# A change to a kernel

A Trainium2 kernel in raw Bass. Each change is traced through the code before it is run; then its result is given, and at the end why.

## The inputs

From the reference program:

~~~python
D_MODEL = 1024
BATCH = 1
SEQ = 256
DEPTH = 4
HEAD_DIM = 64
N_HEADS = D_MODEL // HEAD_DIM
D_FF = 2816
NORM_EPS = 1e-6
N_MIXERS = 3
REL_BUCKETS = 32
REL_MAX_DIST = 1024
QBLK = 128
A_KV_HEADS = 2
A_WINDOW = 128
B_KV_GROUPS = 4
CMP_LEN = 32
CMP_STRIDE = 16
CMP_HIDDEN = 256
SLC_BLK = 64
SLC_TOPK = 16
B_WINDOW = 512
B_QCHUNK = 128
MOBA_BLK = 256
MOBA_TOPK = 3
MOBA_QCHUNK = 64
NEG = -1e30
TINY = 1e-30
A_IN = N_HEADS * HEAD_DIM + 2 * A_KV_HEADS * HEAD_DIM
B_IN = N_HEADS * HEAD_DIM + 6 * B_KV_GROUPS * HEAD_DIM + 3 * N_HEADS
C_IN = 3 * N_HEADS * HEAD_DIM
N_A_LAYERS = (DEPTH + 2) // 3
N_B_LAYERS = (DEPTH + 1) // 3
N_C_LAYERS = DEPTH // 3
DEPTH_2 = 1
GRID_W = 64
N_Q_HEADS = 8
N_KV_HEADS = 2
GQA_GROUP = N_Q_HEADS // N_KV_HEADS
ATTN_W = N_Q_HEADS * HEAD_DIM
KV_W = N_KV_HEADS * HEAD_DIM
Q_BLOCK = 128
ROPE_THETA = 10000.0
SSD_HEAD_DIM = 64
SSD_HEADS = 8
SSD_W = SSD_HEADS * SSD_HEAD_DIM
SSD_GROUPS = 2
HEADS_PER_GROUP = SSD_HEADS // SSD_GROUPS
def setup_inputs(seed=0):
    out = dict(first_inputs(seed))
    for name, value in second_inputs(seed + 1).items():
        if name != "x":
            out[name + "_2"] = value
    return out
def setup_inputs(seed=0):
    import zlib
    import numpy as np
    out = dict(_drawn_inputs(seed))
    spreads = {}
    factors = {'norm_mix_w_2': 8.0,
     'b_gate_2': 8.0,
     'q_norm_w_2': 8.0,
     'k_norm_w_2': 8.0,
     'conv_b_2': 8.0,
     'dt_bias_2': 3.019,
     'd_skip_2': 81.421,
     'ssd_norm_w_2': 8.0,
     'norm_ffn_w_2': 7.272,
     'b_router_group_2': 8.0,
     'b_router_expert_2': 33.271}
    for name, (base, spread) in spreads.items():
        noise = np.random.default_rng([zlib.crc32(name.encode()), seed]).standard_normal(out[name].shape)
        drawn = base * np.exp(spread * noise) if base else spread * noise
        out[name] = __import__('jax').numpy.asarray(drawn.astype(out[name].dtype))
    for name, factor in factors.items():
        out[name] = (out[name] * factor).astype(out[name].dtype)
    return out
~~~

## The kernel

This version passes the check below. Parts that the changes do not touch are left out, as marked.

~~~python
from contextlib import ExitStack
import numpy as np
import concourse.bass as bass
from concourse import mybir
F32 = mybir.dt.float32
F32R = mybir.dt.float32r
I32 = mybir.dt.int32
ALU = mybir.AluOpType
ACT = mybir.ActivationFunctionType
AX = mybir.AxisListType.X
P = 128
SEQ = 256
NT = SEQ // P
D = 1024
KT = D // P
HD = 64
# ... lines 17 to 32 left out
N_CMP = 15
CMP_STRIDE = 16
CMP_LEN = 32
CMP_ROW_TILES = CMP_LEN * HD // P
G_B = 4
# ... lines 38 to 53 left out
SLOTS = 5 * P
# ... lines 55 to 103 left out
        blocks.append(dict(kind="ffn", layer=i, sub=0))
        blocks.append(dict(kind="ABCA"[i], layer=i, j=i // 3))
        blocks.append(dict(kind="ffn", layer=i, sub=1))
    blocks.append(dict(kind="H"))
    blocks.append(dict(kind="moe"))
    return blocks if which is None else [blocks[i] for i in which]
def expert_units():
    slots, units = [], []
# ... lines 112 to 114 left out
        slots.append(dict(n=n, pos=pos, e=j // 2, h=j % 2))
        tiles = (0, 1) if pos == 0 else (pos + 1,)
        for T in tiles:
# ... lines 118 to 126 left out
        self.kind = kind
        self.tiles = 4 if kind == "H" else 8
        self.gqa = kind != "C"
        self.quads = list(range(self.tiles // 2))
# ... lines 131 to 138 left out
        self.raw0, self.raw1, self.raw2, self.slots_used = \
# ... lines 140 to 161 left out
        self.scores, self.sbias, self.smax, self.sexp, self.coef, self.psc = \
            some("scores sbias smax sexp coef psc")
        self.pT, self.pT_sb, self.oPV, self.oT_sb = \
            some("pT pT_sb oPV oT_sb")
        self.cmp_small, self.z2, self.gelu, self.chidT_ps = \
            some("cmp_small z2 gelu chidT_ps")
        self.chidT, self.kcb_ps, self.kcb, self.s_cmp, self.cmp_arg, self.cmp_exp = \
# ... lines 169 to 196 left out
class Program:
    def __init__(self, nc, ins, out, blocks, ctx):
        self.nc, self.ins, self.out, self.blocks = nc, ins, out, blocks
# ... lines 200 to 264 left out
        self.zc = mix("cmp_tokens", [P, 2, G_B, SEQ])
        self.z2 = mix("cmp_blocks", [P, 2, CMP_ROW_TILES, G_B * N_CMP])
        self.chid = mix("cmp_hidden", [P, 2, SEQ])
        self.chidT = mix("cmp_hiddenT", [P, 2, 2, G_B * N_CMP])
        self.kcb = mix("cmp_keysT", [P, G_B * N_CMP])
        self.vcb = mix("cmp_values", [P, G_B, HD])
        self.cw2 = mix("cmp_w2", [P, 2, 2, HD])
# ... lines 272 to 369 left out
        self.psum = self.ctx.enter_context(nc.psum_tensor("psum_all", [P, 8, 512], F32))
# ... lines 371 to 378 left out
        self.sem = Semaphores(self.nc, self.ctx)
        self.sem_raw = [self.sem.raw0, self.sem.raw1, self.sem.raw2]
        self.chain = {"act": 0, "dve": 0, "pool": 0}
    def plan(self):
        ins = self.ins
# ... lines 384 to 387 left out
        for n, b in enumerate(self.blocks):
# ... lines 389 to 408 left out
            else:
# ... lines 410 to 417 left out
                for f, load in enumerate(b["loads"]):
                    last = max((q for q, it in enumerate(b["items"]) if it["fill"] == f), default=None)
# ... lines 420 to 448 left out
    def mixer_layout(self, b):
        ins, kind = self.ins, b["kind"]
        loads, items = [], []
        def cols(w, *ranges):
            loads.append(("cols", w, ranges))
            return len(loads) - 1
        def T(f, c0, dst, **kw):
            items.append(dict(form="T", fill=f, c0=c0, dst=dst, **kw))
        def N(f, c0, n, dsts, **kw):
            for a in range(NT):
                items.append(dict(form="N", fill=f, a=a, c0=c0, n=n, dst=dsts[a], **kw))
        def Q(f, r):
            T(f, 128 * (r % 4), self.qT[:, r, :])
        if kind == "A":
            w = ins["a_w_in"][b["j"]]
            kv = cols(w, (1024, 256))
            qs = [cols(w, (512 * c, 512)) for c in range(2)]
            T(kv, 0, None, both=0)
            Q(qs[0], 0)
            N(kv, 128, 128, [self.v[:, a, 0:128] for a in range(NT)])
            for r in range(1, 8):
                Q(qs[r // 4], r)
            b["ahead"] = 6
            b["steps"] = [[6], [7], [8], [9], [10]]
            b["need_qk"] = [4, 6, 8, 10]
            b["need_v"] = [[2, 3]] * 4
            b["wo_step"] = 6
            wo = ins["a_w_out"][b["j"]]
# ... lines 477 to 507 stand in the diff
            vs, qs, ks = [], [], []
            vs.append(cols(w, (2 * D, 512)))
            for c in range(2):
                qs.append(cols(w, (512 * c, 512)))
                ks.append(cols(w, (D + 512 * c, 512)))
            vs.append(cols(w, (2 * D + 512, 512)))
            def K(r):
                T(ks[r // 4], 128 * (r % 4), self.kT[:, r, :])
            def V(c, a):
                items.append(dict(form="N", fill=vs[c], a=a, c0=0, n=512, dst=self.v[:, a, 512 * c:512 * c + 512]))
            Q(qs[0], 0), K(0), V(0, 0), V(0, 1), Q(qs[0], 1), K(1), Q(qs[0], 2)
            K(2), Q(qs[0], 3), K(3), Q(qs[1], 4), K(4), Q(qs[1], 5), K(5), V(1, 0)
            Q(qs[1], 6), K(6), Q(qs[1], 7), K(7), V(1, 1)
            b["ahead"] = 7
            b["steps"] = [[7, 8], [9, 10], [11, 12], [13, 14], [15, 16], [17, 18], [19]]
            b["need_qk"] = [5, 9, 13, 18]
            b["need_v"] = [[2, 3]] * 2 + [[14, 19]] * 2
            b["wo_step"] = 7
            wo = ins["c_w_out"][0]
        else:
            w = ins["w_in_2"][0]
            c0 = H_QK + 128 + SSD_W
            f = cols(w, (c0, 4 * P))
            for t in range(4):
                T(f, t * P, None)
            f = cols(w, (c0 + 4 * P, 2 * P + 2 * SSD_H))
            for t in range(2):
                T(f, t * P, None)
            N(f, 2 * P, 2 * SSD_H, [self.dt[:, a, :] for a in range(NT)])
            f = cols(w, (H_QK, 128 + SSD_W))
            N(f, 128, SSD_W, [self.z[:, a, :] for a in range(NT)], silu=True)
            N(f, 0, 128, [self.v[:, a, 0:128] for a in range(NT)])
            f = cols(w, (0, H_QK))
# ... lines 541 to 557 left out
        sem = self.sem.chain_dve if name == "dve" else self.sem.chain_act
# ... lines 559 to 567 left out
def stream_weights(K, sp):
    ins = K.ins
# ... lines 570 to 594 left out
    for b in K.blocks:
        n0 = b["fill0"]
        if b["kind"] == "ffn":
            w_in, w_out = ffn_weights(b)
            for i in range(RING):
# ... lines 600 to 603 left out
                if n == 0:
                    for dst, src in parts[:2]:
                        sp.dma_start(dst[:, :, 0:P], src[:, :, 0:P]).then_inc(K.sem.raw_first, 16)
                    for j, (dst, src) in enumerate(parts[:2]):
                        sp.dma_start(dst[:, :, P:], src[:, :, P:]).then_inc(K.sem_raw[j], 16)
                    dst, src = parts[2]
                    sp.dma_start(dst, src).then_inc(K.sem_raw[2], 16)
                    continue
                for j, (dst, src) in enumerate(parts):
                    wait_landed(j, n)
                    sp.dma_start(dst, src).then_inc(K.sem_raw[j], 16)
# ... lines 615 to 618 left out
            with sp.Fori(RING + up, NPAIR + up) as j1:
# ... lines 620 to 624 left out
                dst = K.raw[:, bass.ds(slot, 1), :].rearrange("p a s -> p (a s)")
# ... lines 626 to 629 left out
                for j, (dst, src) in enumerate(parts):
                    sp.wait_ge(K.sem_raw[j], landed)
                    sp.dma_start(dst, src).then_inc(K.sem_raw[j], 16)
        elif b["kind"] == "moe":
            w1 = ins["w1_2"][0].rearrange("e (k p) f -> e p k f", p=P)
# ... lines 635 to 638 left out
            for s in b["slots"]:
# ... lines 640 to 651 left out
                for j, (dst, src) in enumerate(parts):
                    wait_landed(j, n)
                    sp.dma_start(dst, src).then_inc(K.sem_raw[j], 16)
        else:
            if b["kind"] == "H":
                sp_hybrid_tables(K, sp, b)
            for f, load in enumerate(b["loads"]):
                n = n0 + f
                wait_free(n)
                for j, (dst, src) in enumerate(mixer_parts(K, load, slot_view(n % RING))):
                    wait_landed(j, n)
                    sp.dma_start(dst, src).then_inc(K.sem_raw[j], 16)
# ... lines 664 to 678 left out
def store_x(K, sp):
    out = K.out[0].rearrange("(a p) d -> p a d", p=P)
    for h, a in x_order(None):
        cols = slice(h * 512, (h + 1) * 512)
        sp.wait_ge(K.sem.x_right if h else K.sem.x_left, 2 * (len(K.blocks) - 1) + a + 1)
        sp.dma_start(out[:, a, cols], K.x[:, a, cols]).then_inc(K.sem.out_done, 16)
# ... lines 685 to 696 left out
def dve_rstd(K, dve, dst, ss, inv_n, factor=1.0):
# ... lines 698 to 760 left out
    K.nc.vector.scalar_tensor_tensor(out=K.xs[:, a, half(h)], in0=y_half(K, h, a),
                                     scalar=root_d * (0.5 if b["kind"] == "ffn" else 1.0), in1=K.gain[1][:, half(h)],
                                     op0=ALU.mult, op1=ALU.mult).then_inc(K.sem.y_scaled, 1)
def dve_add_left(K, dve, b, a, first):
    cols = slice(0, P) if first else slice(P, 512)
# ... lines 766 to 768 left out
    K.nc.vector.scalar_tensor_tensor(out=x, in0=K.xs[:, a, cols], scalar=K.st[:, POST_R + a:POST_R + a + 1],
                                     in1=x, op0=ALU.mult, op1=ALU.add)\
        .then_inc(K.sem.x_first if first else K.sem.x_left, 1)
# ... lines 772 to 775 left out
    K.nc.vector.scalar_tensor_tensor(out=x, in0=K.xs[:, a, half(1)], scalar=K.st[:, POST_R + a:POST_R + a + 1],
                                     in1=x, op0=ALU.mult, op1=ALU.add).then_inc(K.sem.x_right, 1)
# ... lines 778 to 812 left out
    K.nc.vector.scalar_tensor_tensor(out=K.hT_lo[:, k, :], in0=turned_k(K, k), scalar=g,
                                     in1=K.hT_hi[:, k, :].bitcast(F32), op0=ALU.mult, op1=ALU.subtract)\
# ... lines 815 to 835 left out
def act_into_turned(K, act, prev, b):
# ... lines 837 to 842 left out
    if prev is None:
        act.wait_ge(K.sem.raw_first, 32)
        K.nc.scalar.activation(K.gu_hi[:, 0, :, :], raw_gu(K, F0 % RING, 0), ACT.Copy).then_inc(K.sem.gu_hi, 1)
# ... lines 846 to 868 left out
    K.nc.scalar.activation(K.r2_bc[:, :], K.psum[:, 4, 0:SEQ], ACT.Copy).then_inc(K.sem.r2_bc, 1)
# ... lines 870 to 874 left out
def keep_clock(K, count, bank=7):
# ... lines 876 to 901 left out
        ins = K.nc.tensor.matmul(K.psum[:, 4, a * P:(a + 1) * P],
                                 K.st[:, PRE_R + a:PRE_R + a + 1].to_broadcast([P, P]), K.ident,
                                 start=True, stop=True)
# ... lines 905 to 922 left out
def act_split_gu(K, act, t, slot, landed):
    act.wait_ge(K.sem_raw[0], landed)
    act.wait_ge(K.sem_raw[1], landed)
    K.nc.scalar.activation(K.gu_hi[:, t, :, :], raw_gu(K, slot, t), ACT.Copy).then_inc(K.sem.gu_hi, 1)
def act_split_dn(K, act, t, slot, landed, dn_free):
# ... lines 928 to 930 left out
    K.nc.scalar.activation(K.dn_hi[:, t, :], raw_dn(K, slot, t), ACT.Copy).then_inc(K.sem.dn_hi, 1)
# ... lines 932 to 939 left out
def act_ffn(K, act, b):
# ... lines 941 to 945 left out
    def silu(t, done, free, first=False):
        gate, up = (0, 2) if first else (4 + 2 * t, 5 + 2 * t)
# ... lines 948 to 950 left out
        nc.scalar.activation(K.cross[:, 0, :], K.psum[:, gate, SEQ:], ACT.Copy).then_inc(K.sem.gate_cross, 1)
# ... lines 952 to 954 left out
        nc.scalar.activation(K.cross[:, 1, :], K.psum[:, up, SEQ:], ACT.Copy).then_inc(K.sem.up_cross, 1)
# ... lines 956 to 976 left out
    last = b["pairs"] - 1
    after = K.blocks[n + 1] if n + 1 < len(K.blocks) else None
# ... lines 979 to 988 left out
def dve_ffn(K, dve, b):
# ... lines 990 to 994 left out
    def times_up(t, done, first=False):
        gate, up = (K.psum[:, 0, 0:SEQ], K.psum[:, 2, 0:SEQ]) if first else \
            (K.psum[:, 4 + 2 * t, 0:SEQ], K.psum[:, 5 + 2 * t, 0:SEQ])
        dve.wait_ge(K.sem.gate_cross, done)
        nc.vector.tensor_tensor(K.sg[:, t, :], gate, K.cross[:, 0, :], ALU.add).then_inc(K.sem.gate_sum, 1)
# ... lines 1000 to 1028 left out
    last = b["pairs"] - 1
# ... lines 1030 to 1032 left out
    after = K.blocks[b["n"] + 1] if b["n"] + 1 < len(K.blocks) else None
# ... lines 1034 to 1057 left out
def pe_ffn(K, pe, b):
# ... lines 1059 to 1103 left out
    def down(t, lo_done, first=False, last=False):
# ... lines 1105 to 1129 left out
    down(1, T0 + b["tiles"], last=True)
    pe.wait_ge(K.sem.y_done, 4 * (b["n"] + 1))
    pe.nop().then_inc(K.sem.down_done, 1)
def wait_evac(K, eng, b, q):
    it = b["items"][q]
    eng.wait_ge(K.sem.evac_act if it["by"] == "act" else K.sem.evac_dve, it["ev"])
def units_of(b):
# ... lines 1137 to 1152 stand in the diff
    nc, att, units, items = K.nc, b["attn"], b["units"], b["items"]
    U0, S0, Q0, turn = b["unit0"], b["sunit0"], b["out0"], b["t"]
    landed = set()
    def wait_fill(f):
        slot, here = K.fill_of(b, f)
        if f not in landed:
            for j in range(3):
                pe.wait_ge(K.sem_raw[j], here)
            landed.add(f)
        return slot
    def product(q, k):
        it, bank = items[q], item_bank(q)
        slot = wait_fill(it["fill"])
        (_, total), = b["loads"][it["fill"]][2]
        w = K.raw[:, slot, 0:KT * total].rearrange("p (k f) -> p k f", k=KT)
        if it["form"] == "T":
            return nc.tensor.matmul(K.psum[:, bank, 0:SEQ], w[:, k, it["c0"]:it["c0"] + P], K.hT[:, k, :],
                                    start=k == 0, stop=k == KT - 1)
        a, n = it["a"], it["n"]
        return nc.tensor.matmul(K.psum[:, bank, 0:n], K.hT[:, k, a * P:(a + 1) * P], w[:, k, it["c0"]:it["c0"] + n],
                                start=k == 0, stop=k == KT - 1)
    def project(q):
        if q >= 3:
            wait_evac(K, pe, b, q - 2)
        for k in range(KT):
            ins = product(q, k)
        ins.then_inc(K.sem.proj, 1)
    def scores(x):
        if x["a"] == 0:
            wait_evac(K, pe, b, b["need_qk"][4 * x["stage"] + x["quad"]])
        if x["si"]:
            pe.wait_ge(K.sem.sbias, S0 + x["si"])
        for t in range(2):
            for half in range(2):
                hs = slice(half * HD, (half + 1) * HD)
                ins = nc.tensor.matmul(K.psum[:, half, t * SEQ:t * SEQ + x["nk"]],
                                       K.qT[hs, 2 * x["quad"] + t, x["a"] * P:(x["a"] + 1) * P],
                                       K.kT[hs, att.ktile(x["quad"], t, x["s"]), 0:x["nk"]],
                                       start=True, stop=True)
        ins.then_inc(K.sem.scores, 1)
    def transposes(x):
        u, h0 = x["u"], 4 * x["quad"]
# ... lines 1195 to 1201 left out
        else:
            pe.wait_ge(K.sem.psc, S0 + x["si"] + 1)
# ... lines 1204 to 1208 left out
    def values(x):
        u, quad = x["u"], x["quad"]
        pe.wait_ge(K.sem.pT_sb, U0 + u + 1)
        if u >= 2:
            pe.wait_ge(K.sem.oT_sb, Q0 + u - 1)
        if x["si"] is not None:
            wait_evac(K, pe, b, b["need_v"][4 * x["stage"] + quad][x["a"]])
        bank, nj = 6 + u % 2, x["nk"] // P
        for half in range(2):
# ... lines 1218 to 1241 left out
    def output_first(g):
        a, half = first_half[g]
        if g == 0:
            pe.wait_ge(K.sem.oT_sb, b["outs"] - 4)
            wait_evac(K, pe, b, len(items) - 1)
            wait_evac(K, pe, b, len(items) - 2)
        if g == 2:
            pe.wait_ge(K.sem.sbias, S0 + len(scored_units(b)))
        ins = output(0, a, half)
# ... lines 1251 to 1262 left out
                ins.then_inc(K.sem.proj, 1)
    pe_rstd_rows(K, pe, b)
    for q in range(2, b["ahead"]):
# ... lines 1266 to 1273 stand in the diff
            project(q)
        if b["kind"] == "B":
            pe_compress(K, pe, b, j - b["cmp_step"])
        if j >= b["wo_step"] and done < 4:
            output_first(done)
            done += 1
        if j >= 2:
            values(units[j - 2])
# ... lines 1282 to 1289 stand in the diff
    nc, kind, units, items = K.nc, b["kind"], b["units"], b["items"]
    U0, S0, Q0 = b["unit0"], b["sunit0"], b["out0"]
    scored = scored_units(b)
    def evacuate_turned(q):
        it, bank = items[q], item_bank(q)
        if it["form"] != "T":
            return
        dve.wait_ge(K.sem.proj, b["item0"] + q + 1)
        if it.get("zc") is not None:
            kv, c = it["zc"]
            for h in range(2):
                src, r2 = K.psum[h * HD:(h + 1) * HD, bank, 0:SEQ], K.r2_bc[h * HD:(h + 1) * HD, :]
                nc.vector.tensor_tensor(K.zc[0:HD, kv, 2 * c + h, :], src, r2, ALU.mult)
                ins = nc.vector.tensor_tensor(K.zc[HD:P, kv, 2 * c + h, 0:SEQ - 1], src[:, 1:SEQ], r2[:, 1:SEQ],
                                              ALU.mult)
        elif it.get("both") is not None:
            for h in range(2):
                for to in range(2):
                    ins = nc.vector.tensor_tensor(K.kT[to * HD:(to + 1) * HD, it["both"] + h, :],
                                                  K.psum[h * HD:(h + 1) * HD, bank, 0:SEQ],
                                                  K.r2_bc[h * HD:(h + 1) * HD, :], ALU.mult)
        else:
            ins = nc.vector.tensor_tensor(it["dst"], K.psum[:, bank, 0:SEQ], K.r2_bc[:, :], ALU.mult)
        ins.then_inc(K.sem.evac_dve, 1)
    def biased(x):
        i, nk, hs = x["si"], x["nk"], slice(4 * x["quad"], 4 * x["quad"] + 4)
        src = K.psum[:, 0:2, :].rearrange("p b (h k) -> p (b h) k", h=2)[:, :, 0:nk]
        dst = K.SQ(x)
        dve.wait_ge(K.sem.scores, S0 + i + 1)
        if i >= 4:
            dve.wait_ge(K.sem.pT, U0 + scored[i - 4]["u"] + 1)
        if kind == "A" and x["a"] == 1:
            nc.vector.scalar_tensor_tensor(out=dst[:, :, 0:P], in0=src[:, :, 0:P], scalar=SCALE,
                                           in1=K.biasA[:, hs, :], op0=ALU.mult, op1=ALU.add)
            nc.vector.scalar_tensor_tensor(out=dst[:, :, P:], in0=src[:, :, P:], scalar=SCALE,
                                           in1=K.bias[:, hs, P:], op0=ALU.mult, op1=ALU.add)\
                .then_inc(K.sem.sbias, 1)
        else:
            nc.vector.scalar_tensor_tensor(out=dst, in0=src, scalar=SCALE, in1=K.bias[:, hs, SEQ - nk:],
                                           op0=ALU.mult, op1=ALU.add).then_inc(K.sem.sbias, 1)
        dve.wait_ge(K.sem.sbias, S0 + i + 1)
        m = K.am[:, i % RINGS, :]
        K.link(dve, "dve", nc.vector.tensor_reduce(out=m, in_=dst, axis=AX, op=ALU.max))
        if kind == "A":
            K.link(dve, "dve", nc.vector.tensor_tensor(m, m, K.sink[:, b["j"], hs], ALU.max))
            K.link(dve, "dve", nc.vector.tensor_tensor(K.se[:, i % RINGS, :], K.sink[:, b["j"], hs], m, ALU.subtract))
        nc.vector.tensor_scalar(m, m, -1.0, None, ALU.mult).then_inc(K.sem.smax, 1)
    def coefficients(x):
        i = x["si"]
        dve.wait_ge(K.sem.sexp, S0 + i + 1)
        d, co = K.den[:, i % RINGS, :], K.coef[:, i % RINGS, :]
        if kind == "A":
            K.link(dve, "dve", nc.vector.tensor_tensor(d, d, K.se[:, i % RINGS, :], ALU.add))
        K.link(dve, "dve", nc.vector.tensor_scalar(d, d, TINY, None, ALU.max))
        if kind == "B":
            h0 = 4 * x["quad"]
            gate = K.bgate[:, x["a"], 3 * h0:3 * h0 + 12].rearrange("p (t h c) -> p h t c", t=2, c=3)
            K.link(dve, "dve", nc.vector.reciprocal(d, d))
            nc.vector.tensor_tensor(co.rearrange("p (h t) -> p h t", h=2), d.rearrange("p (h t) -> p h t", h=2),
                                    gate[:, :, :, 1 + x["s"]], ALU.mult).then_inc(K.sem.coef, 1)
        else:
            nc.vector.reciprocal(co, d).then_inc(K.sem.coef, 1)
    def copy_out(x):
# ... lines 1353 to 1360 stand in the diff
        ins.then_inc(K.sem.oT_sb, 1)
    dve.wait_ge(K.sem.r2_bc, b["t"] + 1)
    for q in range(b["ahead"]):
        evacuate_turned(q)
    dve.wait_ge(K.sem.bias_turned, len(bias_chunks(K)))
# ... lines 1366 to 1375 stand in the diff
            dve_compress(K, dve, b, j - b["cmp_step"])
        if j >= 2:
            copy_out(units[j - 2])
def act_mixer(K, act, b):
    nc, kind, units, items = K.nc, b["kind"], b["units"], b["items"]
    U0, S0 = b["unit0"], b["sunit0"]
    scored = scored_units(b)
    def evacuate_tokens(q):
        it = items[q]
        if it["form"] != "N":
            return
        act.wait_ge(K.sem.proj, b["item0"] + q + 1)
        r2 = K.st[:, PRE_R + it["a"]:PRE_R + it["a"] + 1]
        nc.scalar.activation(it["dst"], K.psum[:, item_bank(q), 0:it["n"]], ACT.Sigmoid if it.get("gate") else ACT.Copy,
                             scale=r2).then_inc(K.sem.evac_act, 1)
    def exps(x):
        i = x["si"]
        act.wait_ge(K.sem.smax, S0 + i + 1)
        for r in range(4):
            s = K.SQ(x)[:, r, 0:x["nk"]]
            ins = nc.scalar.activation(s, s, ACT.Exp, bias=K.am[:, i % RINGS, r:r + 1],
                                       accum_out=K.den[:, i % RINGS, r:r + 1])
        if kind == "A":
            ins = nc.scalar.activation(K.se[:, i % RINGS, :], K.se[:, i % RINGS, :], ACT.Exp)
        ins.then_inc(K.sem.sexp, 1)
    def copy_pT(x):
# ... lines 1402 to 1405 left out
        if x["si"] is None:
            ins = nc.scalar.activation(K.PT[0:N_CMP, u % 2, 0, :], K.psum[0:N_CMP, 4, :], ACT.Copy)
        else:
            nj = x["nk"] // P
            ins = nc.scalar.activation(K.PT[:, u % 2, 0:nj, :], K.psum[:, 4:4 + nj, :], ACT.Copy)
        ins.then_inc(K.sem.pT_sb, 1)
    for q in range(b["ahead"]):
        evacuate_tokens(q)
# ... lines 1414 to 1421 stand in the diff
            act_compress(K, act, b, j - b["cmp_step"])
    act.wait_ge(K.sem.oT_sb, b["outs"])
def pool_mixer(K, pool, b):
    S0 = b["sunit0"]
    for x in scored_units(b):
        pool.wait_ge(K.sem.coef, S0 + x["si"] + 1)
        s = K.SQ(x)
        K.nc.gpsimd.tensor_tensor(s, s, K.coef[:, x["si"] % RINGS, :].unsqueeze(2).to_broadcast([P, 4, x["nk"]]),
# ... lines 1430 to 1442 left out
def act_bias(K, act):
    for i, chunk in enumerate(bias_chunks(K)):
        act.wait_ge(K.sem.bias_product, i + 1)
        K.nc.scalar.activation(chunk, K.psum[:, 4 + i % 2, :], ACT.Copy).then_inc(K.sem.bias_turned, 1)
def pool_compress_loads(K, pool, b):
    nc, ins = K.nc, K.ins
    if b["n"]:
        pool.wait_ge(K.sem.y_done, 4 * b["n"])
    with nc.allow_non_contiguous_dma(reason="position table, 2048 elements"):
        for kv in range(2):
            nc.gpsimd.dma_start(K.cpos[:, kv, :], ins["b_cmp_pos"][0, kv].rearrange("(l t) d -> (t d) l", t=2))\
                .then_inc(K.sem.cmp_small, 16)
    for kv in range(2):
        nc.gpsimd.dma_start(K.cw2[:, kv, :, :], ins["b_cmp_w2"][0, kv].rearrange("(j p) d -> p j d", p=P))\
            .then_inc(K.sem.cmp_small, 16)
def dve_compress(K, dve, b, step):
    nc = K.nc
    def link(i):
        K.link(dve, "dve", i)
    def wide(x):
# ... lines 1463 to 1469 stand in the diff
            pos = K.cpos[:, kv, :].unsqueeze(2).unsqueeze(3).to_broadcast([P, CMP_ROW_TILES, G_B, N_CMP])
            nc.vector.tensor_tensor(K.z2[:, kv, :, :].rearrange("p l (g n) -> p l g n", g=G_B), src, pos, ALU.add)\
                .then_inc(K.sem.z2, 1)
# ... lines 1473 to 1483 stand in the diff
        for a in range(NT):
            pc, m = K.pc[:, a, :, :], K.cs[:, 2 * a, :]
# ... lines 1486 to 1492 stand in the diff
            nc.vector.tensor_tensor(pc, pc, wide(m), ALU.subtract).then_inc(K.sem.cmp_arg, 1)
    if step == 5:
        for a in range(NT):
            pc, d = K.pc[:, a, :, :], K.cs[:, 2 * a + 1, :]
            ok = K.cst[:, C_CMPOK + a * N_CMP:C_CMPOK + (a + 1) * N_CMP].unsqueeze(1).to_broadcast([P, NH, N_CMP])
# ... lines 1498 to 1502 left out
            gate = K.bgate[:, a, :].rearrange("p (q t h c) -> p q h t c", q=4, t=2, c=3)[:, :, :, :, 0]
            dq = d.rearrange("p (q h t) -> p q h t", q=4, h=2)
            link(nc.vector.tensor_tensor(dq, dq, gate, ALU.mult))
            nc.vector.tensor_tensor(pc, pc, wide(d), ALU.mult).then_inc(K.sem.pc, 1)
def act_compress(K, act, b, step):
    nc = K.nc
# ... lines 1509 to 1515 stand in the diff
            pc = K.pc[:, a, :, :]
            nc.scalar.activation(pc, pc, ACT.Exp).then_inc(K.sem.cmp_exp, 1)
def pe_compress(K, pe, b, step):
    nc, M = K.nc, G_B * N_CMP
    if step in (0, 1):
        kv = step
        slot, landed = K.fill_of(b, b["w1_fill"] + kv)
# ... lines 1523 to 1552 stand in the diff
    if step == 4:
        pe.wait_ge(K.sem.kcb, 1)
        for a in range(NT):
# ... lines 1556 to 1562 stand in the diff
def sp_hybrid_tables(K, sp, b):
    nc, ins = K.nc, K.ins
    if b["n"]:
        sp.wait_ge(K.sem.y_done, 4 * (b["n"] - 1))
# ... lines 1567 to 1572 left out
    for dst, src in ((K.dtb[:, :], ins["dt_bias_2"]), (K.alog[:, :], ins["a_log_2"])):
        sp.dma_start(dst, src.rearrange("o r h -> o (r h)").to_broadcast([P, 2 * SSD_H])).then_inc(K.sem.h_small, 16)
    for dst, src, n in ((K.dskip[:, :], ins["d_skip_2"], SSD_H), (K.qkw[:, 0, :], ins["q_norm_w_2"], HD),
                        (K.qkw[:, 1, :], ins["k_norm_w_2"], HD), (K.ssdw[:, :], ins["ssd_norm_w_2"], SSD_W)):
        sp.dma_start(dst, src.to_broadcast([P, n])).then_inc(K.sem.h_small, 16)
# ... lines 1578 to 1581 left out
    K.nc.gpsimd.dma_start(K.bgrow[:, :], K.ins["b_gate_2"][0:1, :]).then_inc(K.sem.h_bias_row, 16)
H_SMALL = 16 * (CONV_T + 1 + 2 + 4)
SSD_PARTS = ((0, 0, 0, SEQ), (1, 0, 0, P), (0, 1, P, SEQ), (1, 1, 0, SEQ))
TRI = C_TRI - C_FIRST
HEAD_ITEMS = ((14, 15), (16,), (), (17,), (), (18,), (), (19,))
UNIT_ITEMS = ((20,), (21,), (22,), (23,), (), ())
def hybrid_bank(q):
    return (0, 2, 3, 1, 5)[q] if q < 5 else item_bank(q)
def products_masked(K, n, g):
    return K.cb[:, g, n // 2, :] if n in (0, 3) else K.cb_part[:, g, n - 1, :]
def mixed(K, n, h):
    return K.mm[:, h % 2, n // 2, :] if n in (0, 3) else K.mm_part[:, h % 2, n - 1, :]
def tri(K, way, jt, i0=0, i1=SEQ):
    o = TRI + (way * NT + jt) * SEQ
    return K.c2[:, o + i0:o + i1]
def pair_of_banks(K, bank):
    return K.psum[:, bank:bank + 2, :].rearrange("p h n -> p (h n)")
def scores_of(K, x):
    return (K.S01 if x["si"] < 2 else K.Sx)[:, x["si"] % 2, :, :]
def pe_hybrid(K, pe, b):
    nc, att, units, items = K.nc, b["attn"], b["units"], b["items"]
    U0, S0, Q0, turn = b["unit0"], b["sunit0"], b["out0"], b["t"]
# ... lines 1604 to 1611 left out
    def product(q, k):
        it, bank = items[q], hybrid_bank(q)
        slot = wait_fill(it["fill"])
# ... lines 1615 to 1681 left out
    def turn_qk():
# ... lines 1683 to 1685 left out
        for t in range(5):
            for a in range(NT):
                bank, o = (0, 0) if t == 4 else (4 + t // 2, t % 2 * SEQ)
# ... lines 1689 to 1691 left out
    def scores(x):
        if x["u"] == 0:
            pe.wait_ge(K.sem.h_qT, 1)
            pe.wait_ge(K.sem.h_kT, 1)
        else:
            pe.wait_ge(K.sem.sbias, S0 + x["si"])
        for t in range(2):
            for half in range(2):
                hs = slice(half * HD, (half + 1) * HD)
                ins = nc.tensor.matmul(K.psum[:, half, t * SEQ:(t + 1) * SEQ],
                                       K.qT[hs, 2 * x["quad"] + t, x["a"] * P:(x["a"] + 1) * P],
                                       K.kT[hs, att.ktile(x["quad"], t, 0), :], start=True, stop=True)
        ins.then_inc(K.sem.scores, 1)
# ... lines 1705 to 1714 left out
    def values(x):
# ... lines 1716 to 1720 left out
        if u >= 2:
            pe.wait_ge(K.sem.oT_sb, Q0 + u - 1)
        for half in range(2):
# ... lines 1724 to 1798 left out
    pe.wait_ge(K.sem.oT_sb, b["outs"])
    wait_evac(K, pe, b, len(items) - 1)
    wait_evac(K, pe, b, len(items) - 2)
# ... lines 1802 to 1817 left out
def dve_hybrid(K, dve, b):
    nc, units, items = K.nc, b["units"], b["items"]
# ... lines 1820 to 1909 left out
    def scaled(x):
        i = x["si"]
        src = K.psum[:, 0:2, :].rearrange("p b (h k) -> p (b h) k", h=2)
        dve.wait_ge(K.sem.scores, S0 + i + 1)
# ... lines 1914 to 1918 left out
    def coefficients(x):
        i = x["si"]
        dve.wait_ge(K.sem.sexp, S0 + i + 1)
        d, co = K.den[:, i % RINGS, :], K.coef[:, i % RINGS, :]
        link(nc.vector.tensor_scalar(d, d, TINY, None, ALU.max))
        nc.vector.reciprocal(co, d).then_inc(K.sem.coef, 1)
    def copy_out(x):
        dve.wait_ge(K.sem.oPV, U0 + x["u"] + 1)
        nc.vector.tensor_copy(K.oT[:, 2 * x["quad"]:2 * x["quad"] + 2, x["a"] * P:(x["a"] + 1) * P],
                              K.psum[:, 6 + x["u"] % 2, 0:2 * P].rearrange("p (t s) -> p t s", t=2))\
            .then_inc(K.sem.oT_sb, 1)
# ... lines 1930 to 2017 left out
def act_hybrid(K, act, b):
    nc, units, items = K.nc, b["units"], b["items"]
    U0, S0 = b["unit0"], b["sunit0"]
    def evacuate_tokens(q):
        it = items[q]
        act.wait_ge(K.sem.proj, b["item0"] + q + 1)
        nc.scalar.activation(it["dst"], K.psum[:, hybrid_bank(q), 0:it["n"]], ACT.Silu if it.get("silu") else ACT.Copy,
                             scale=K.st[:, PRE_R + it["a"]:PRE_R + it["a"] + 1]).then_inc(K.sem.evac_act, 1)
# ... lines 2026 to 2034 left out
    def exps(x):
        i = x["si"]
        act.wait_ge(K.sem.smax, S0 + i + 1)
        for r in range(4):
            s = scores_of(K, x)[:, r, :]
            ins = nc.scalar.activation(s, s, ACT.Exp, bias=K.am[:, i % RINGS, r:r + 1],
                                       accum_out=K.den[:, i % RINGS, r:r + 1])
        ins.then_inc(K.sem.sexp, 1)
    def copy_pT(x):
# ... lines 2044 to 2047 left out
        nc.scalar.activation(K.PT[:, u % 2, :, :], K.psum[:, 4:6, :], ACT.Copy).then_inc(K.sem.pT_sb, 1)
# ... lines 2049 to 2062 left out
    nc.scalar.activation(K.xtok[:, :, :], K.psum[:, 6:8, :], ACT.Copy).then_inc(K.sem.h_xtok, 1)
# ... lines 2064 to 2084 left out
    nc.scalar.activation(K.qT[:, 0:4, :], K.psum[:, 4:6, :], ACT.Copy).then_inc(K.sem.h_qT, 1)
# ... lines 2086 to 2096 left out
    wait_evac(K, act, b, len(items) - 1)
    for part in range(2):
        for a in range(NT):
            g = K.gates[:, a, part * D:(part + 1) * D]
            nc.scalar.activation(g, g, ACT.Sigmoid).then_inc(K.sem.h_zs, 1)
    for a in range(NT):
        act.wait_ge(K.sem.h_mT_ps, a + 1)
        nc.scalar.activation(K.hT[:, 0:4, a * P:(a + 1) * P], K.psum[:, 4 + 2 * a, :].rearrange("p (k s) -> p k s", s=P),
                             ACT.Copy).then_inc(K.sem.h_mT_act, 1)
def pool_hybrid(K, pool, b):
    S0 = b["sunit0"]
    for x in b["units"]:
        pool.wait_ge(K.sem.coef, S0 + x["si"] + 1)
        s = scores_of(K, x)
        K.nc.gpsimd.tensor_tensor(s, s, K.coef[:, x["si"] % RINGS, :].unsqueeze(2).to_broadcast([P, 4, SEQ]),
                                  ALU.mult).then_inc(K.sem.psc, 1)
E_LOADS = 7 * 16
def pool_router_loads(K, pool, b):
    nc, ins = K.nc, K.ins
# ... lines 2116 to 2140 left out
def pe_route(K, pe, b):
# ... lines 2142 to 2167 left out
    for big in (True, False):
        for k in range(KT):
            if k >= 4:
                pe.wait_ge(K.sem.e_h_lo, k - 3 if big else k + 1)
            cols = slice(0, SEQ) if big else slice(SEQ, SLOTS)
# ... lines 2173 to 2177 left out
def act_route(K, act, b):
# ... lines 2179 to 2181 left out
    for k in range(4):
        act.wait_ge(K.sem.x_tr, KT * b["t"] + (k | 1) + 1)
        nc.scalar.activation(K.hT[:, k, :], turned_x(K, k), ACT.Copy, scale=gain_col(K, b, k)).then_inc(K.sem.e_turn_act, 1)
    act_x_square(K, act, b, 1, 0)
    act_x_square(K, act, b, 1, 1)
    for a in range(NT):
        nc.scalar.activation(K.xg_hi[:, a, :], K.x[:, a, :], ACT.Copy).then_inc(K.sem.e_x_hi, 1)
# ... lines 2189 to 2227 left out
        ins = nc.vector.tensor_tensor(hot, tmp, wide(t1), ALU.is_equal)
# ... lines 2229 to 2307 left out
def act_hi_expert(K, act, b, n, t, free=None):
# ... lines 2309 to 2322 left out
def act_experts(K, act, b):
    nc, T0, units, F0 = K.nc, b["tile0"], b["units"], b["fill0"]
    last_slot = len(b["slots"]) - 1
    def hidden_high(x):
# ... lines 2327 to 2330 left out
        nc.scalar.activation(K.hid_hi[:, u % 2, :], K.psum[:, 6 + u % 2, 0:SEQ], ACT.Copy).then_inc(K.sem.hid_hi, 1)
# ... lines 2332 to 2342 left out
    for x in units:
# ... lines 2344 to 2353 left out
        gate, _ = gate_up_bank(K, u)
        nc.scalar.activation(K.sg[:, u % 2, :], gate, ACT.Silu,
                             scale=K.ws[:, x["T"], 4:5]).then_inc(K.sem.silu, 1)
# ... lines 2357 to 2365 left out
def dve_experts(K, dve, b):
    nc, T0, units, F0 = K.nc, b["tile0"], b["units"], b["fill0"]
# ... lines 2368 to 2383 left out
        for T in range(SLOTS // P):
            nc.vector.tensor_scalar(K.back[:, T, :], K.psum[:, 4, 0:SEQ], K.pidx[:, T:T + 1], None, ALU.is_equal)\
                .then_inc(K.sem.e_back, 1)
    for x in units:
        u, n = x["u"], x["n"]
        if u:
            before = units[u - 1]
# ... lines 2391 to 2417 left out
def pe_experts(K, pe, b):
    nc, T0, units = K.nc, b["tile0"], b["units"]
    order = [x["T"] for x in units if x["last"]]
# ... lines 2421 to 2439 left out
            ins = nc.tensor.matmul(out, tokens(x["T"], k)[0], weight(K.ge_lo, k), start=False, stop=k == KT - 1)
# ... lines 2441 to 2447 left out
    def down(x):
        u, T = x["u"], x["T"]
        pe.wait_ge(K.sem.hid_lo, T0 + u + 1)
        pe.wait_ge(K.sem.dn_hi, T0 + 2 * x["n"] + 2)
        if x["first"] and T > 2:
            pe.wait_ge(K.sem.e_y_lo, 2 * (order.index(T - 1) + 1))
# ... lines 2454 to 2464 left out
    def scatter(T):
        pe.wait_ge(K.sem.e_y_lo, 2 * (order.index(max(T, 1)) + 1))
# ... lines 2467 to 2476 left out
    for T in range(4):
# ... lines 2478 to 2503 left out
        for T in range(4):
# ... lines 2505 to 2508 left out
    for T in range(4):
# ... lines 2510 to 2544 left out
def pe_start_rest(K, pe):
    rows = KT * len(K.gain_rows)
# ... lines 2547 to 2565 left out
def dve_start_rest(K, dve):
    rows = KT * len(K.gain_rows)
    dve.wait_ge(K.sem.gains_ps, 2)
    K.nc.vector.tensor_copy(K.gcol[:, KT:rows], K.psum[:, 3, KT:rows]).then_inc(K.sem.gcol, 1)
# ... lines 2570 to 2582 left out
        K = Program(nc, ins, out, blocks, ctx)
# ... lines 2584 to 2689 left out
~~~

## The check

Each version is built for the chip and then run in the instruction-level simulator with its race detector on. The run must end, and the outputs must be finite and agree with the reference within bounds. A version can fail by a data race, a semaphore race, a deadlock, NaN or inf, wrong values, a read of memory that it has not written, or a refusal by the build. The simulator fills memory that was never written with NaN and refuses most reads of bytes that still belong to an earlier tile.

## Change 1, to the kernel above

~~~diff
--- before.py
+++ after.py
@@ -477,31 +477,36 @@
         elif kind == "B":
             w = ins["b_w_in"][0]
             win = cols(w, (2048, 560))
-            qs = [cols(w, (512 * c, 512)) for c in range(2)]
+            qs = [cols(w, (0, 512))]
+            kvc = cols(w, (1024, 512))
+            qs.append(cols(w, (512, 512)))
+            b["w1_fill"] = len(loads)
+            for kv in range(2):
+                loads.append(("rows", ins["b_cmp_w1"][0, kv], 0, CMP_ROW_TILES))
             slc = cols(w, (1536, 512))
-            kvc = cols(w, (1024, 512))
             T(win, 0, None, both=4)
             Q(qs[0], 0)
             N(win, 512, 48, [self.bgate[:, a, :] for a in range(NT)], gate=True)
             N(win, 256, 256, [self.v[:, a, 256:512] for a in range(NT)])
             T(win, 128, None, both=6)
-            for r in range(1, 8):
+            for r in range(1, 6):
                 Q(qs[r // 4], r)
+            for c in range(2):
+                T(kvc, 128 * c, None, zc=(0, c))
+            for r in range(6, 8):
+                Q(qs[r // 4], r)
+            for c in range(2):
+                T(kvc, 256 + 128 * c, None, zc=(1, c))
             T(slc, 0, None, both=0)
+            N(slc, 256, 256, [self.v[:, a, 0:256] for a in range(NT)])
             T(slc, 128, None, both=2)
-            N(slc, 256, 256, [self.v[:, a, 0:256] for a in range(NT)])
-            for kv in range(2):
-                for c in range(2):
-                    T(kvc, 256 * kv + 128 * c, None, zc=(kv, c))
             b["ahead"] = 9
-            b["steps"] = [[9], [10], [11], [12], [13], [14], [15, 16], [17, 18], [19, 20], [21]]
-            b["need_qk"] = [7, 9, 11, 13, 14, 14, 15, 15]
-            b["need_v"] = [[4, 5]] * 4 + [[16, 17]] * 4
-            b["cmp_step"] = 10
+            b["steps"] = [[9], [10], [11], [12, 13], [14], [15], [16, 17], [18], [19], [20], [21]]
+            b["need_qk"] = [7, 9, 11, 15, 18, 18, 21, 21]
+            b["need_v"] = [[4, 5]] * 4 + [[19, 20]] * 4
+            b["zc_last"] = 17
+            b["cmp_step"] = 8
             b["wo_step"] = 22
-            b["w1_fill"] = len(loads)
-            for kv in range(2):
-                loads.append(("rows", ins["b_cmp_w1"][0, kv], 0, CMP_ROW_TILES))
             wo = ins["b_w_out"][0]
         elif kind == "C":
             w = ins["c_w_in"][0]
@@ -1137,16 +1142,27 @@
     att, units, si = b["attn"], [], 0
     if b["kind"] == "H":
         order = [(a, quad, 0) for a in range(NT) for quad in att.quads]
+    elif b["kind"] == "B":
+        order = [(a, quad, 1) for quad in att.quads for a in range(NT)]
+        local = [(a, quad, 0) for quad in att.quads for a in range(NT)]
+        short = [(a, quad, 2) for quad in (0, 1) for a in range(NT)] + [(a, quad, 2) for a in range(NT) for quad in (2, 3)]
+        order += local[:6] + short[:2] + local[6:7] + short[2:4] + local[7:] + short[4:]
     else:
-        order = [(a, quad, s) for s in ((1, 0, 2) if b["kind"] == "B" else (0,)) for quad in att.quads for a in range(NT)]
+        order = [(a, quad, 0) for quad in att.quads for a in range(NT)]
+    before = {}
     for u, (a, quad, s) in enumerate(order):
         scored = s < 2
-        units.append(dict(a=a, quad=quad, s=s, si=si if scored else None, q=u, u=u, stage=u // 8, first=True, last=True,
+        units.append(dict(a=a, quad=quad, s=s, si=si if scored else None, q=u, u=u,
+                          stage=(1, 0, 2)[s] if b["kind"] == "B" else 0, adds_to=before.get((a, quad)),
                           nk=N_CMP if not scored else SEQ if b["kind"] == "H" else P * (a + 1)))
+        before[a, quad] = u
         si += scored
     return units
 def scored_units(b):
     return [u for u in b["units"] if u["si"] is not None]
+def scored_in_step(b, j):
+    scored = scored_units(b)
+    return scored[j] if 0 <= j < len(scored) else None
 def item_bank(q):
     return 0 if q == 0 else 2 if q % 2 else 3
 def pe_mixer(K, pe, b):
@@ -1266,8 +1282,8 @@
         project(q)
     done = 0
     for j in range(len(units) + 2):
-        if j < len(units) and units[j]["si"] is not None:
-            scores(units[j])
+        if scored_in_step(b, j):
+            scores(scored_in_step(b, j))
         if j >= 2:
             transposes(units[j - 2])
         for q in b["steps"][j] if j < len(b["steps"]) else ():
@@ -1282,8 +1298,8 @@
     while done < 4:
         output_first(done)
         done += 1
-    pe.wait_ge(K.sem.oT_sb, b["outs"])
     for a in range(NT):
+        pe.wait_ge(K.sem.oT_sb, Q0 + 1 + max(x["u"] for x in units if x["a"] == a))
         for half in range(2):
             output(1, a, half).then_inc(K.sem.y_done, 1)
 def dve_mixer(K, dve, b):
@@ -1353,8 +1369,8 @@
         dve.wait_ge(K.sem.oPV, U0 + x["u"] + 1)
         dst = K.oT[:, 2 * x["quad"]:2 * x["quad"] + 2, x["a"] * P:(x["a"] + 1) * P]
         src = K.psum[:, 6 + x["u"] % 2, 0:2 * P].rearrange("p (t s) -> p t s", t=2)
-        if x["stage"]:
-            dve.wait_ge(K.sem.oT_sb, Q0 + x["u"] - 7)
+        if x["adds_to"] is not None:
+            dve.wait_ge(K.sem.oT_sb, Q0 + x["adds_to"] + 1)
             ins = nc.vector.tensor_tensor(dst, src, dst, ALU.add)
         else:
             ins = nc.vector.tensor_copy(dst, src)
@@ -1366,10 +1382,10 @@
     if kind == "B":
         wait_evac(K, dve, b, 3)
     for j in range(len(units) + 2):
-        if 1 <= j <= len(units) and units[j - 1]["si"] is not None:
-            coefficients(units[j - 1])
-        if j < len(units) and units[j]["si"] is not None:
-            biased(units[j])
+        if scored_in_step(b, j - 1):
+            coefficients(scored_in_step(b, j - 1))
+        if scored_in_step(b, j):
+            biased(scored_in_step(b, j))
         for q in b["steps"][j] if j < len(b["steps"]) else ():
             evacuate_turned(q)
         if kind == "B":
@@ -1414,8 +1430,8 @@
     for j in range(len(units) + 2):
         if j >= 2:
             copy_pT(units[j - 2])
-        if j < len(units) and units[j]["si"] is not None:
-            exps(units[j])
+        if scored_in_step(b, j):
+            exps(scored_in_step(b, j))
         for q in b["steps"][j] if j < len(b["steps"]) else ():
             evacuate_tokens(q)
         if kind == "B":
@@ -1463,7 +1479,7 @@
         return x.unsqueeze(2).to_broadcast([P, NH, N_CMP])
     if step == -1:
         dve.wait_ge(K.sem.cmp_small, 64)
-        wait_evac(K, dve, b, len(b["items"]) - 1)
+        wait_evac(K, dve, b, b["zc_last"])
         for kv in range(2):
             z = K.zc[:, kv, :, :]
             src = bass.AP(z.tensor, z.offset, [list(z.ap[0]), [2, CMP_ROW_TILES], [SEQ, G_B], [CMP_STRIDE, N_CMP]])
@@ -1473,11 +1489,11 @@
     if step == 2:
         dve.wait_ge(K.sem.chidT_ps, 1)
         nc.vector.tensor_copy(K.chidT[:, :, :, :].rearrange("p v j n -> p (v j n)"),
-                              K.psum[:, 2, 0:4 * G_B * N_CMP]).then_inc(K.sem.chidT, 1)
+                              K.psum[:, 6, SEQ:SEQ + 4 * G_B * N_CMP]).then_inc(K.sem.chidT, 1)
     if step == 3:
         dve.wait_ge(K.sem.kcb_ps, 1)
-        nc.vector.tensor_copy(K.kcb[:, :], K.psum[:, 3, 0:G_B * N_CMP])
-        nc.vector.tensor_copy(K.vcb[0:N_CMP, :, :].rearrange("p g d -> p (g d)"), K.psum[0:N_CMP, 2, SEQ:SEQ + G_B * HD])\
+        nc.vector.tensor_copy(K.kcb[:, :], K.psum[:, 7, SEQ:SEQ + G_B * N_CMP])
+        nc.vector.tensor_copy(K.vcb[0:N_CMP, :, :].rearrange("p g d -> p (g d)"), K.psum[0:N_CMP, 6, SEQ:SEQ + G_B * HD])\
             .then_inc(K.sem.kcb, 1)
     if step == 4:
         dve.wait_ge(K.sem.s_cmp, 1)
@@ -1486,7 +1502,7 @@
             mask = K.cst[:, C_CMPM + a * N_CMP:C_CMPM + (a + 1) * N_CMP].unsqueeze(1).to_broadcast([P, NH, N_CMP])
             for half in range(2):
                 slots = pc.rearrange("p (q h t) n -> p q h (t n)", q=4, h=2)[:, :, half, :]
-                ps = K.psum[:, 2 + half, a * P:a * P + 8 * N_CMP].rearrange("p (q c) -> p q c", q=4)
+                ps = K.psum[:, 6 + half, SEQ + a * P:SEQ + a * P + 8 * N_CMP].rearrange("p (q c) -> p q c", q=4)
                 link(nc.vector.tensor_scalar(slots, ps, SCALE, None, ALU.mult))
             link(nc.vector.tensor_tensor(pc, pc, mask, ALU.add))
             link(nc.vector.tensor_reduce(out=m, in_=pc, axis=AX, op=ALU.max))
@@ -1509,7 +1525,7 @@
     if step == 1:
         act.wait_ge(K.sem.slots_used, K.fills[b["fill0"] + b["w1_fill"] + 1][1] + 1)
         nc.scalar.activation(K.chid[0:G_B * N_CMP, :, :],
-                             K.psum[0:G_B * N_CMP, 2:4, 0:SEQ], ACT.Gelu_apprx_tanh).then_inc(K.sem.gelu, 1)
+                             K.psum[0:G_B * N_CMP, 6:8, SEQ:], ACT.Gelu_apprx_tanh).then_inc(K.sem.gelu, 1)
     if step == 4:
         for a in range(NT):
             act.wait_ge(K.sem.cmp_arg, a + 1)
@@ -1523,30 +1539,28 @@
         pe.wait_ge(K.sem.z2, kv + 1)
         for j in range(3):
             pe.wait_ge(K.sem_raw[j], landed)
-        wait_evac(K, pe, b, len(b["items"]) - 1)
-        wait_evac(K, pe, b, len(b["items"]) - 2)
         w1 = K.raw[:, slot, 0:CMP_ROW_TILES * SEQ].rearrange("p (r f) -> p r f", f=SEQ)
         for r in range(CMP_ROW_TILES):
-            ins = nc.tensor.matmul(K.psum[0:M, 2 + kv, 0:SEQ], K.z2[:, kv, r, :], w1[:, r, :],
+            ins = nc.tensor.matmul(K.psum[0:M, 6 + kv, SEQ:], K.z2[:, kv, r, :], w1[:, r, :],
                                    start=r == 0, stop=r == CMP_ROW_TILES - 1)
         ins.then_inc(K.sem.slots_used, 1)
     if step == 2:
         pe.wait_ge(K.sem.gelu, 1)
         for kv in range(2):
             for j in range(2):
-                o = (2 * kv + j) * M
-                ins = nc.tensor.transpose(K.psum[:, 2, o:o + M], K.chid[0:M, kv, j * P:(j + 1) * P],
+                o = SEQ + (2 * kv + j) * M
+                ins = nc.tensor.transpose(K.psum[:, 6, o:o + M], K.chid[0:M, kv, j * P:(j + 1) * P],
                                           K.ident[0:M, 0:M])
         ins.then_inc(K.sem.chidT_ps, 1)
     if step == 3:
         pe.wait_ge(K.sem.chidT, 1)
         for half in range(2):
             for j in range(2):
-                nc.tensor.matmul(K.psum[half * HD:(half + 1) * HD, 3, 0:M], K.cw2[:, 0, j, :], K.chidT[:, 0, j, :],
+                nc.tensor.matmul(K.psum[half * HD:(half + 1) * HD, 7, SEQ:SEQ + M], K.cw2[:, 0, j, :], K.chidT[:, 0, j, :],
                                  start=j == 0, stop=j == 1)
         for g in range(G_B):
             for j in range(2):
-                ins = nc.tensor.matmul(K.psum[0:N_CMP, 2, SEQ + g * HD:SEQ + (g + 1) * HD],
+                ins = nc.tensor.matmul(K.psum[0:N_CMP, 6, SEQ + g * HD:SEQ + (g + 1) * HD],
                                        K.chidT[:, 1, j, g * N_CMP:(g + 1) * N_CMP], K.cw2[:, 1, j, :],
                                        start=j == 0, stop=j == 1)
         ins.then_inc(K.sem.kcb_ps, 1)
@@ -1556,7 +1570,7 @@
             for h in range(NH):
                 g, hs = h // (NH // G_B), slice((h % 2) * HD, (h % 2 + 1) * HD)
                 t = h // 2
-                ins = nc.tensor.matmul(K.psum[:, 2 + h % 2, a * P + t * N_CMP:a * P + (t + 1) * N_CMP],
+                ins = nc.tensor.matmul(K.psum[:, 6 + h % 2, SEQ + a * P + t * N_CMP:SEQ + a * P + (t + 1) * N_CMP],
                                        K.qT[hs, t, a * P:(a + 1) * P],
                                        K.kcb[hs, g * N_CMP:(g + 1) * N_CMP], start=True, stop=True)
         ins.then_inc(K.sem.s_cmp, 1)
~~~

### Trace

1. The hunks in order.
 - Load and item lists of kind B: new fill order, steps, `need_qk`, `need_v`, `zc_last` 17 and `cmp_step` 8.
 - `units_of`: a new unit order for B, `adds_to` in place of first/last, and `scored_in_step`.
 - `pe_mixer`: scores go by scored index; the final `oT_sb` wait is per `a`.
 - `dve_mixer`: `copy_out` waits on `adds_to`; coefficients and bias go by scored index. `act_mixer`: exps likewise.
 - `dve_compress`, `act_compress`, `pe_compress`: PSUM moves from banks 2 and 3 to columns 256 to 511 of banks 6 and 7; two `wait_evac` lines go.

2. Items of B by hand: 0 both=4; 1 Q0; 2,3 gate; 4,5 v; 6 both=6; 7 to 11 Q1 to Q5; 12,13 zc(0,·); 14,15 Q6,Q7; 16,17 zc(1,·); 18 both=0; 19,20 v; 21 both=2. There are 22 items. `ahead` 9 covers 0 to 8 and the steps cover 9 to 21. `zc_last` 17 is the last zc item. `need_qk` 7, 9, 11, 15 names Q1, Q3, Q5, Q7; 18 and 21 name the two slc key items. `need_v` [19, 20] is the pair of slc values. The indices agree.

3. Can the new fill order deadlock? Fills: win 0, qs0 1, kvc 2, qs1 3, w1 4 and 5, slc 6. Kind C needs fills 1, 2 and 0 together (Q0, K0, then V), so the ring has at least three slots. With three, fill 5 needs fill 2's last item, 17 at step 6. Fill 6 needs fill 3's last item, 15 at step 5. Item 18 runs at step 7, so slc can arrive. The next fill, 7, needs w1's first slot, used at step 8. A larger ring is looser. The bodies of `wait_free` and `plan` are left out, but no cycle follows from the printed lines.

4. Unit order: u 0 to 7 have s=1; 8 to 13 are local; 14,15 short; 16 local (si 14); 17,18 short; 19 local (si 15); 20 to 23 short. Score 14 is made at step 14 and transposed at step 18. Is its buffer overwritten in between? `biased` at i waits for the `pT` of `scored[i-4]`, and i ends at 15, so nothing later reuses it. At i=14 the wait is for u=10, transposed at step 12. Score 12 (quad 2, s=0) needs item 21, projected at step 10. These waits can be met.

5. `adds_to`: for u=16, (0,3), the earlier unit is u=6, and the wait is `Q0 + 7`. The DVE has passed that copy long before. At the tail, the last `a=0` unit is 21 and the wait is `Q0 + 22`. `output_first(0)` waits for `outs - 4`, or 20 copies, by which time quads 0 and 1 are complete (u=14, 15, 17, 18). The oT reads hold.

6. Compression timing: the DVE does z2 at step 7 after evacuating 17 at step 6. PE step 0 runs at j=8, step 1 at j=9, step 2 at j=10, step 3 at j=11 and step 4 at j=12. The DVE's step 5 is j=13, and the first short transpose (u=14) is PE j=16. The chain of z2, slots_used, gelu, chidT_ps, chidT, kcb_ps, kcb, s_cmp and cmp_arg runs forward.

7. Columns: step 0 writes 256 to 511 of a bank. Step 2 ends at 256+240=496. Step 4 ends at 256+128+120=504. `values` and `copy_out` use columns 0 to 255 (`0:2 * P`), so the bytes are disjoint. Does a `start` in one half damage the other's sum? The Trainium skill's PSUM page says it clears bits of the whole bank but leaves data. Each compress group opens and closes in one call on PE, before `values`, so no group is open across another's start.

8. Disjoint bytes do not close the matter: the same page says two engines on one bank and quadrant collide even at disjoint columns, reads against reads included, and that ordering must be by bank. So every pair on banks 6 and 7 needs an order.
 - PE step 0 (bank 6, j=8) against `copy_out(4)`: `z2` is signalled by the DVE in step 7, after step 6's `copy_out(4)`. Ordered.
 - PE step 1 (bank 7, j=9) against `copy_out(5)`: `scores` at j=9 waits `sbias` `S0 + 9`, signalled by `biased(8)` in DVE step 8, after step 7's `copy_out(5)`. Ordered.

9. Next, ACT's gelu at j=9. It waits only for `slots_used` and reads `K.psum[0:G_B * N_CMP, 6:8, SEQ:]`, partitions 0 to 59 of both banks. PE goes from `pe_compress(1)` straight to `values(7)`, which writes bank 6+7%2=7. Its printed waits are `pT_sb` at `U0 + 8`, `oT_sb` at `Q0 + 6` and evacuation of item 4 or 5. Does one of these come after gelu? ACT's order at j=9 is `copy_pT(7)`, `exps(9)`, `evacuate_tokens(20)`, then gelu, so `pT_sb` reaches `U0 + 8` before gelu. `oT_sb` at `Q0 + 6` is `copy_out(5)`. None waits for `gelu`; PE waits `gelu` only at j=10. So `values(7)` writes bank 7, quadrants 0 and 1 among them, while ACT may be reading it.

10. The DVE's `copy_out(7)` then reads bank 7 after waiting only on `oPV`, with no wait on gelu either.
 A second case: at j=12 PE signals `s_cmp` and goes to `values(10)`, writing bank 6. DVE step 4 waits `s_cmp` and reads `K.psum[:, 6 + half, SEQ + ...]`. `values(10)` needs `pT_sb` at `U0 + 11` from ACT and `oT_sb` at `Q0 + 9`, which is `copy_out(8)` from DVE step 10. Neither follows the DVE's step 4 reads. The same shape stands at j=10 between the `chidT` copy of bank 6 and `values(8)`.

11. Did the earlier code have this exposure? It put compression in banks 2 and 3 behind evacuation of the last two items, apart from the `values` banks. `act_route` waits `(k | 1) + 1`, an allowance consistent with waiting for both halves of a bank. The move to half-banks loses such separation. How the race detector treats disjoint columns is not printed, which leaves some doubt.

12. Weighing: indices, fills, waits and values hold, and no hang appears. The first fault is `values(7)` in bank 7 unordered with gelu's read of that bank, followed by the DVE reads at j=10 and j=12 against `values(8)` and `values(10)`. The forecast is a data race in the form of a PSUM bank conflict; if only bytes were compared, the version would likely pass.

Verdict before the run: it fails with a data race (chance of passing: 40 in 100).

### Result

The version failed with a data race.

~~~text
PsumBankConflict: PSUM bank conflict (core 0): Activation READ(psum_all) and the earlier PE WRITE(psum_all) both use PSUM bank 7, partitions 0-31, and nothing orders them: the earlier instruction is PE instruction #3581 and engine Activation is only synchronized with PE instructions through #3579.
Prior Instruction I-10267 :  PE Matmult out=[dt.float32@psum_all_set+3584:[[4096, 64], [1, 256]]] in=[dt.float32@probsT_74_set+1536:[[2048, 128], [1, 256]], dt.float32@v_tok_70_set+1472:[[2048, 128], [1, 64]]] start_tensor_calc=False stop_tensor_calc=True tile_size=(128, 64) tile_position=(0, 0) 
Current Instruction I-2351 : ACT Activation wait:S[slots_used]>=3 out=[dt.float32@cmp_hidden_77_set:[[512, 60], [1, 512]]] in=[dt.float32@psum_all_set+3328:[[4096, 60], [512, 2], [1, 256]], 0, 1, 0] func=ActivationFunctionType.Gelu_apprx_tanh  update:S[gelu]++1
~~~

## Trying a fix

Step 9 found it: Activation's gelu, waiting only `slots_used`>=3, reads bank 7 beside PE #3581 of `values(7)`, ordered only through #3579. Step 10 adds the DVE readers. `pe_compress` must await each reader, and steps 3 and 4 also `copy_out(8)` and `copy_out(9)`, finished by no current wait.

~~~diff
--- before.py
+++ after.py
@@ -1545,6 +1545,7 @@
                                    start=r == 0, stop=r == CMP_ROW_TILES - 1)
         ins.then_inc(K.sem.slots_used, 1)
+    if step == 1:
+        pe.wait_ge(K.sem.gelu, 1)
     if step == 2:
-        pe.wait_ge(K.sem.gelu, 1)
         for kv in range(2):
             for j in range(2):
@@ -1553,6 +1554,7 @@
                                           K.ident[0:M, 0:M])
         ins.then_inc(K.sem.chidT_ps, 1)
+        pe.wait_ge(K.sem.chidT, 1)
     if step == 3:
-        pe.wait_ge(K.sem.chidT, 1)
+        pe.wait_ge(K.sem.oT_sb, b["out0"] + 9)
         for half in range(2):
             for j in range(2):
@@ -1565,6 +1567,7 @@
                                        start=j == 0, stop=j == 1)
         ins.then_inc(K.sem.kcb_ps, 1)
+        pe.wait_ge(K.sem.kcb, 1)
     if step == 4:
-        pe.wait_ge(K.sem.kcb, 1)
+        pe.wait_ge(K.sem.oT_sb, b["out0"] + 10)
         for a in range(NT):
             for h in range(NH):
@@ -1575,4 +1578,5 @@
                                        K.kcb[hs, g * N_CMP:(g + 1) * N_CMP], start=True, stop=True)
         ins.then_inc(K.sem.s_cmp, 1)
+        pe.wait_ge(K.sem.cmp_arg, 2)
 def sp_hybrid_tables(K, sp, b):
     nc, ins = K.nc, K.ins
~~~

PE now reaches `values(7)` to `values(10)` only after `gelu`, `chidT`, `kcb` and the second `cmp_arg`; the `oT_sb` counts put `copy_out(8)` and `copy_out(9)` before the writes of steps 3 and 4. The new risk is a deadlock, yet each awaited read needs, of PE, only work that PE has already issued. A second fault in the reordered tail or in left-out buffer sharing could still show, but a pass is more likely. Chance of passing: 80 in 100.

The patched version passed the check.

The pass confirms that the six waits together leave no pair on banks 6 and 7 that the detector rejects; none was tested alone, the two on `oT_sb` included, and no chip ran the patched version. The patch cures the fault and keeps the change. It gives up the overlap of `values(7)` to `values(10)` with the compression reads. The wait for `cmp_arg` 2 also covers arithmetic after the last PSUM read.

## Why change 1 failed

The deciding rule is order by bank and quadrant, whatever the columns; it stands in the message and in the Trainium skill's PSUM page. Before the change, compression worked in banks 2 and 3, apart from `values`, and two `wait_evac` lines held it behind the last two evacuations. By that page a chip would be harmed whenever the accesses overlap: an error status and wrong data.

The trace in hindsight. The forecast was right. Step 9 decided it, down to the pair of instructions and the bank.

Step 11 rested on a guess about `act_route`, whose `turned_x` body is not printed; step 3 on the ring size and the unprinted `wait_free`.

The result settles step 11's doubt: the detector objects to disjoint columns of one bank. The failing run stopped before the further pairs of step 10: `copy_out(7)` against gelu, and the `chidT` copy and the step 4 reads in bank 6 against `values(8)` and `values(10)`. The patched version orders them.

Step 8 asked for every pair but its list was short. `copy_out(8)` reads bank 6 against the writes of `pe_compress` step 3, and `copy_out(9)` reads bank 7 against those of step 4. The waits already there end at the DVE work before each copy. Step 10 also left out a pair in bank 7: the DVE's `kcb` reads against `values(9)`. The waits for `kcb` and `cmp_arg` 2 order these. No run reported any of these three pairs; the code shows them.

To carry over. When PSUM scratch moves into the unused columns of a bank that another pipeline writes, list every cross-engine pair on that bank and partition quadrant, in both directions, and find the wait that orders each; disjoint columns order nothing.
